# Four residual layers with mixed sequence mixers, MLPs and adaptive modulation

A Trainium2 kernel in raw Bass, and a series of changes to it. Each change is traced through the code, then its result is given.

The activations `x` stay in SBUF while each layer runs a norm, a mixer and an MLP. Weights stream into two staging slots; ScalarE and VectorE split each chunk into a high and a low part (`whi`, `wlo`), and TensorE adds three products per chunk into PSUM. Modulation units run beside the products: GpSimd multiplies a loaded `ada` slot by `cact`, VectorE reduces it into `adacc`, and TensorE turns it into one PSUM column. Each compute engine has a `Lane` whose semaphore counts its marked instructions, and separate counters such as `w_used`, `ada_mult`, `ada_sum` and `ada_col` order the streams. Hardware loops turn these counts into expressions of the loop index.

## The inputs

The reference program's inputs, by name, type and shape:

~~~text
x: float32 [1, 256, 1024]
c: float32 [1, 1024]
ada_w: float32 [2, 1024, 6144]
ada_b: float32 [2, 6144]
norm_mix: float32 [2, 1024]
norm_mlp: float32 [2, 1024]
w_in_ab: float32 [1, 1024, 3584]
conv_w: float32 [1, 3, 512]
hg_norm: float32 [1, 512]
lb_logits: float32 [3, 512]
w_out_ab: float32 [1, 1024, 1024]
w_qkv: float32 [1, 1024, 3072]
q_norm: float32 [1, 64]
k_norm: float32 [1, 64]
w_out_c: float32 [1, 1024, 1024]
mlp_w1: float32 [2, 1024, 4096]
mlp_w2: float32 [2, 4096, 1024]
mix_norm_2: float32 [2, 1024]
mlp_norm_2: float32 [2, 1024]
mlp_w1_2: float32 [2, 1024, 4096]
mlp_w2_2: float32 [2, 4096, 1024]
ssm_log_dt_2: float32 [1, 64]
ssm_a_re_2: float32 [1, 64, 64]
ssm_a_im_2: float32 [1, 64, 64]
ssm_b_re_2: float32 [1, 64, 64, 16]
ssm_b_im_2: float32 [1, 64, 64, 16]
ssm_c_re_2: float32 [1, 64, 16, 64]
ssm_c_im_2: float32 [1, 64, 16, 64]
ssm_d_2: float32 [1, 1024]
ssm_w_glu_2: float32 [1, 1024, 2048]
kv_norm_2: float32 [1024]
w_kvf_2: float32 [1024, 2064]
b_f_2: float32 [16]
attn_wq_2: float32 [1, 1024, 1024]
attn_wo_2: float32 [1, 1024, 1024]
final_norm_2: float32 [1024]
~~~

## The kernel

This version passes the check below. Parts that the changes do not touch are left out, as marked.

~~~python
from contextlib import ExitStack
import numpy as np
import concourse.bass as bass
from concourse import mybir
F32 = mybir.dt.float32
F32R = mybir.dt.float32r
I32 = mybir.dt.int32
ALU = mybir.AluOpType
ACT = mybir.ActivationFunctionType
AX = mybir.AxisListType
P = 128
D = 1024
S = 256
KT = D // P
FF = 4 * D
CW = 2 * P
NB = S // P
EPS = 1e-6
UNITS = 6 * D // P
MLP_CHUNKS = FF // CW
HG_HEADS = 4
HEADS = 16
HD = D // HEADS
ARENA = 24576
GROUPS = 64
GC = 16
NSTATE = 64
TAPS = 8
NJ = S // TAPS
TWO_PI = 2.0 * np.pi
PI_A = 6.28125
PI_B = 0.001935303211212158
PI_C = TWO_PI - PI_A - PI_B
ROUND = 12582912.0
PARAM_COLS = [("c", KT), ("ada_b", 2 * UNITS), ("norm_mix", 2 * KT), ("norm_mlp", 2 * KT), ("lb", 12),
              ("hg_norm", 4), ("conv_w", 12), ("q_norm", 1), ("k_norm", 1), ("mix_norm_2", 2 * KT),
              ("mlp_norm_2", 2 * KT), ("kv_norm_2", KT), ("final_norm_2", KT), ("ssm_d", KT), ("b_f", 1)]
TOTAL = 14 + 4 + 32 + 12 + 4 + 32 + 8 + 32 + 8 + 4 + 4 + 32
class Mark:
    def __init__(self, lane, count, loop):
        self.lane, self.count, self.loop = lane, count, loop
    def value(self):
        if self.loop is None:
            return self.count
        i, per = self.loop
        return i * per + self.count
class Lane:
    def __init__(self, eng, sem):
        self.eng, self.sem, self.n, self.loop = eng, sem, 0, None
    def mark(self, ins):
        ins.then_inc(self.sem, 1)
        self.n += 1
        return Mark(self, self.n, self.loop)
    def wait(self, *marks):
        for m in marks:
            if m is not None:
                self.eng.wait_ge(m.lane.sem, m.value())
    def after(self):
        self.eng.wait_ge(self.sem, Mark(self, self.n, self.loop).value())
    def last(self):
        return Mark(self, self.n, self.loop)
    def then(self):
        self.after()
        return self.eng
def build(nc, p, out, stop=None):
    ctx = ExitStack()
    with ctx:
        def sb(name, shape, dt=F32):
            return ctx.enter_context(nc.sbuf_tensor(name, shape, dt))
        def sem(name):
            return ctx.enter_context(nc.semaphore(name))
# ... lines 72 to 89 left out
        jt = sb("rotate", [P, P])
        zr = sb("zero_r", [P, S], F32R)
        rstd = sb("rstd", [P, S])
        gain = sb("gain", [P, KT])
        small = sb("small", [P, 64])
        arena = sb("arena", [P, ARENA])
        PS = ctx.enter_context(nc.psum_tensor("PS", [P, 4096], F32))
        def bank(b, n=512, w=1):
            return PS[:, b * 512:b * 512 + n]
        V = Lane(nc.vector, sem("vector_done"))
        A = Lane(nc.scalar, sem("scalar_done"))
        T = Lane(nc.tensor, sem("tensor_done"))
        G = Lane(nc.gpsimd, sem("gpsimd_done"))
# ... lines 103 to 110 left out
        ada_sum = sem("ada_sum")
        ada_col = sem("ada_col")
        s_par = sem("params_here")
        s_par2 = sem("params2_here")
        s_x = sem("x_here")
        s_dma = sem("moves")
        s_out = sem("out_written")
        class Loop:
            def __init__(self, count, **per):
                self.count, self.per = count, [per.get(k, 0) for k in "VATG"]
            def __enter__(self):
                self.cm = nc.Fori(0, self.count)
                i = self.cm.__enter__()
                self.n0 = [l.n for l in lanes]
                for l, q in zip(lanes, self.per):
                    l.loop = (i, q)
                return i
            def __exit__(self, *e):
                if e[0] is None:
                    got = [l.n - n for l, n in zip(lanes, self.n0)]
                    assert got == self.per, (got, self.per)
                for l, n, q in zip(lanes, self.n0, self.per):
                    l.loop = None
                    l.n = n + q * self.count
                return self.cm.__exit__(*e)
        par = {}
        off = 0
        PARS = [(n, w) for n, w in PARAM_COLS]
        ptile = sb("params", [P, sum(w for _, w in PARS)])
        for n, w in PARS:
            par[n] = ptile[:, off:off + w]
            off += w
        nc.sync.dma_start(par["c"], p["params"][:, 0:KT]).then_inc(s_par, 16)
        nc.scalar.dma_start(ptile[:, KT:], p["params"][:, KT:]).then_inc(s_par2, 16)
        nc.scalar.dma_start(x[:], p["x"]).then_inc(s_x, 16)
        G.mark(nc.gpsimd.memset(ident[:], 0.0))
        G.mark(G.then().memset(ones[:], 1.0 / D))
        G.mark(G.then().memset(ones_h[:], 1.0 / P))
        G.mark(G.then().memset(blk[:], 0.0))
        G.after()
        G.mark(G.then().memset(blk[0:64, 0:64], 1.0 / HD))
        G.mark(G.then().memset(blk[64:128, 64:128], 1.0 / HD))
        G.mark(G.then().affine_select(out=ident[:], in_=ident[:], compare_op=ALU.not_equal, fill=1.0,
                                       base=0, pattern=[[-1, P]], channel_multiplier=1))
        G.mark(G.then().memset(jt[:], 0.0))
        G.mark(G.then().affine_select(out=jt[:], in_=jt[:], compare_op=ALU.not_equal, fill=-1.0, base=-64,
                                      pattern=[[-1, P]], channel_multiplier=1))
        G.mark(G.then().affine_select(out=jt[:], in_=jt[:], compare_op=ALU.not_equal, fill=1.0, base=64,
                                      pattern=[[-1, P]], channel_multiplier=1))
        G.mark(G.then().memset(eps[:], EPS))
        G.mark(G.then().memset(zero[:], 0.0))
        G.mark(G.then().memset(one[:], 1.0))
        G.mark(G.then().memset(halfpi[:], float(np.pi / 2)))
        consts = G.mark(G.then().memset(zr[:].bitcast(F32), 0.0))
        masks = [arena[:, ARENA - 1024 + n * P:ARENA - 1024 + (n + 1) * P] for n in range(8)]
        G.mark(G.then().memset(arena[:, ARENA - 1024:ARENA], 0.0))
        for lev in range(7):
            c = 2 ** lev
            view = masks[lev].rearrange("p (n a c) -> p n a c", a=2, c=c)
            G.mark(G.then().memset(view[:, :, 1, :], 1.0))
        for lev in range(7):
            c = 2 ** lev
            n = P // (2 * c)
            view = masks[lev].rearrange("p (n r) -> p n r", n=n)
            G.mark(G.then().affine_select(out=view, in_=view, compare_op=ALU.is_ge, fill=0.0, base=0,
                                          pattern=[[-2 * c, n], [0, 2 * c]], channel_multiplier=1))
            G.mark(G.then().affine_select(out=view, in_=view, compare_op=ALU.is_ge, fill=0.0, base=c - 1,
                                          pattern=[[2 * c, n], [0, 2 * c]], channel_multiplier=-1))
        G.mark(G.then().tensor_copy(masks[7], ident[:]))
        nc.tensor.sem_inc(w_used, 2)
        nc.vector.sem_inc(out_free, 2)
        nc.vector.sem_inc(ada_sum, 4)
        nc.tensor.sem_inc(ada_col, 4)
        cact = small[:, 0:KT]
        nc.scalar.wait_ge(s_par, 16)
        silu_c = A.mark(nc.scalar.activation(small[:, 8:16], par["c"], ACT.Sigmoid))
        V.wait(silu_c)
        c_ready = V.mark(nc.vector.tensor_tensor(cact, small[:, 8:16], par["c"], ALU.mult))
        G.wait(c_ready)
        ada_slot = [0, 0, 0, 0]
        state = {"a": 0, "q": 0}
        segments = []
        def ada_units(n, slots, i=None, turns=1):
            a0 = state["a"]
            for u, s in enumerate(slots):
                a = a0 + u if i is None else i * len(slots) + (a0 + u)
                land = ada_slot[s] + 1 if i is None else i + (ada_slot[s] + 1)
                t = ada[:, s, :].rearrange("p (k n) -> p k n", k=KT)
                nc.gpsimd.wait_ge(ada_here[s], land * 16)
                nc.gpsimd.tensor_tensor(t, t, cact.unsqueeze(2).to_broadcast([P, KT, P]),
                                        ALU.mult).then_inc(ada_mult, 1)
            return a0
        def ada_sums(slots, i=None):
            a0 = state["a"]
            for u, s in enumerate(slots):
                a = a0 + u if i is None else i * len(slots) + (a0 + u)
                t = ada[:, s, :].rearrange("p (k n) -> p n k", k=KT)
                nc.vector.wait_ge(ada_mult, a + 1)
                nc.vector.wait_ge(ada_col, a + (5 - len(slots)))
                nc.vector.tensor_reduce(adacc[:, s, :], t, AX.X, ALU.add).then_inc(ada_sum, 1)
        def ada_cols(slots, i=None):
            a0 = state["a"]
            for u, s in enumerate(slots):
                a = a0 + u if i is None else i * len(slots) + (a0 + u)
                nc.tensor.wait_ge(ada_sum, a + 5)
                nc.tensor.matmul(PS[:, bass.ds(a + 6 * 512, 1)] if i is not None
                                 else PS[:, 3072 + a:3073 + a],
                                 adacc[:, s, :], ones_f[:, 0:1], start=True, stop=True,
                                 skip_group_check=True).then_inc(ada_col, 1)
        def ada_advance(slots, turns=1):
            for s in slots:
                ada_slot[s] += turns
            state["a"] += len(slots) * turns
        ones_f = sb("ones_f", [P, 1])
        ones_ready = V.mark(nc.vector.memset(ones_f[:], 1.0))
        T.wait(ones_ready)
        def mod_add(a0, a1):
            nc.vector.wait_ge(ada_col, a1 + 4)
            return V.mark(nc.vector.tensor_tensor(mod[:, a0:a1], PS[:, 3072 + a0:3072 + a1],
                                                  par["ada_b"][:, a0:a1], ALU.add))
        def prep(q, s):
            nc.scalar.wait_ge(w_here[s], q * 8 + (16 - 8 * s))
            nc.scalar.wait_ge(w_used, q + 1)
            for h in range(2):
                c = slice(h * 1024, (h + 1) * 1024)
                nc.scalar.activation(whi[s][:, c], stage[s][:, c], ACT.Copy).then_inc(w_hi_done, 1)
                nc.vector.wait_ge(w_hi_done, q * 2 + (h + 1))
                nc.vector.tensor_tensor(wlo[s][:, c], stage[s][:, c], whi[s][:, c].bitcast(F32),
                                        ALU.subtract).then_inc(w_lo_done, 1)
        def half_ready(q, h):
            nc.tensor.wait_ge(w_lo_done, q * 2 + (h + 1))
# ... lines 242 to 246 left out
                o, c = o_of(t), slice(t * P, (t + 1) * P)
                for k in range(KT):
                    if t == 0 and k == KT // 2:
                        half_ready(q, 1)
                    for n, (w, a) in enumerate(((wh, hh), (wh, hl), (wl, hh))):
                        first, last = k == 0 and n == 0, k == KT - 1 and n == 2
                        if token_major:
                            m = nc.tensor.matmul(o, a[:, k, c], w[:, k, :], start=first, stop=last)
                        else:
                            m = nc.tensor.matmul(o, w[:, k, c], a[:, k, :], start=first, stop=last)
            m.then_inc(w_used, 1)
        def gemm_chunk(q, s, token_major):
            nc.tensor.wait_ge(out_free, q_out(q) + 1)
            up_products(q, s, lambda t: PS[:, s * 512 + t * S:s * 512 + (t + 1) * S], token_major)
        outs = {"n": 0}
        def q_out(q):
            return q - outs["n"]
        def gemm(n, evac, token_major=False, units=(), per=None, last=False):
            per = dict(per or {})
            segments.append((n // 2, 2, tuple(units)))
            q0 = state["q"]
            if units:
                nc.vector.wait_ge(ada_col, state["a"] + 4)
            with Loop(n // 2, **per) as i:
                for s in range(2):
                    q = i * 2 + (q0 + s)
                    half = units[s * len(units) // 2:(s + 1) * len(units) // 2]
                    prep(q + 1, 1 - s)
                    gemm_chunk(q, s, token_major)
                    if s == 0 and units:
                        ada_units(len(units), units, i)
                        ada_sums(units, i)
                    if s == 1 and units:
                        ada_cols(units, i)
                    evac(i, s, q)
            if units:
                ada_advance(units, n // 2)
            state["q"] += n
        def product_ready(lane, q):
            lane.eng.wait_ge(w_used, q + 3)
        def norm(gain_of, shift_cols, same_x=False, split=True):
            sq = arena[:, 0:KT * S].rearrange("p (k t) -> p k t", k=KT)
            sums = PS[:, 7 * 512:7 * 512 + S]
            A.wait(V.last())
            A.wait(T.last())
            V.wait(A.last())
            if not same_x:
                for k in range(KT):
                    m = A.mark(nc.scalar.activation(sq[:, k, :], x[:, k, :], ACT.Square))
                    T.wait(m)
                    mm = nc.tensor.matmul(sums, ones[:], sq[:, k, :], start=k == 0, stop=k == KT - 1)
                summed = T.mark(mm)
            for k in range(KT):
                scaled = A.mark(nc.scalar.activation(xa[:, k, :], x[:, k, :], ACT.Copy,
                                                     scale=gain_of[:, k:k + 1]))
            if not same_x:
                A.wait(summed)
                root = A.mark(nc.scalar.activation(rstd[:, 0:S], sums, ACT.Sqrt, bias=eps[:]))
                V.wait(root)
                V.mark(nc.vector.reciprocal(rstd[:, 0:S], rstd[:, 0:S]))
                V.after()
            V.wait(scaled)
            prods = []
            for k in range(KT):
                prods.append(V.mark(nc.vector.tensor_tensor(xa[:, k, :], xa[:, k, :], rstd[:, 0:S], ALU.mult)))
            if not split:
                return
            for k in range(KT):
                sh = shift_cols[:, k:k + 1] if shift_cols is not None else zero[:]
                A.wait(prods[k])
                hi = A.mark(nc.scalar.activation(hh[:, k, :], xa[:, k, :], ACT.Identity, bias=sh))
                V.wait(hi)
                lo = V.mark(nc.vector.scalar_tensor_tensor(hl[:, k, :], xa[:, k, :], sh,
                                                           hh[:, k, :].bitcast(F32), ALU.add, ALU.subtract))
            T.wait(lo)
        def gain_mod(g, scale_cols):
            V.after()
            V.mark(nc.vector.scalar_tensor_tensor(gain[:], scale_cols, 1.0, g, ALU.add, ALU.mult))
        def split_act(src, k, waits):
            A.wait(waits)
            hi = A.mark(nc.scalar.activation(hh[:, k, :], src, ACT.Copy))
            V.wait(hi)
            return V.mark(nc.vector.tensor_tensor(hl[:, k, :], src, hh[:, k, :].bitcast(F32), ALU.subtract))
        def residual_evac(gate_cols):
            def evac(i, s, q):
                product_ready(V, q)
                for t in range(2):
                    tile = i * 4 + (2 * s + t)
                    xt = x[:, bass.ds(tile, 1), :].rearrange("p a t -> p (a t)")
                    src = PS[:, s * 512 + t * S:s * 512 + (t + 1) * S]
                    g = gate_cols[:, bass.ds(tile, 1)] if gate_cols is not None else one[:]
                    m = nc.vector.scalar_tensor_tensor(xt, src, g, xt, ALU.mult, ALU.add)
                    V.mark(m)
                V.after()
                nc.vector.sem_inc(out_free, 1)
# ... lines 342 to 346 left out
        def mlp(gate_of, units=()):
            q0 = state["q"]
            segments.append((1, 1, ()))
            segments.append((MLP_CHUNKS - 1, 2, tuple(units)))
            segments.append((1, 1, tuple(units)))
            T.wait(V.last())
            for b in range(4):
                for t in range(2):
                    nc.tensor.matmul(PS[:, b * 512 + t * S:b * 512 + (t + 1) * S], zr[:, 0:P], zr[:],
                                     start=t == 0, stop=False, skip_group_check=True)
            def up(q, s):
                up_products(q, s, lambda t: PS[:, 2048 + t * S:2048 + (t + 1) * S], False)
            def hidden(q, waits):
                product_ready(A, q)
                A.wait(waits)
                V.wait(A.mark(nc.scalar.activation(act_a[:], bank(4), ACT.Relu)))
                V.mark(nc.vector.tensor_tensor(act_a[:], act_a[:], act_a[:], ALU.mult))
            def split_hidden(squared, q_before):
                A.wait(squared)
                product_ready(A, q_before)
                V.wait(A.mark(nc.scalar.activation(ah[:], act_a[:], ACT.Copy)))
                return V.mark(nc.vector.tensor_tensor(al[:], act_a[:], ah[:].bitcast(F32), ALU.subtract))
            def down(q, s, lo):
                wh = whi[s][:].rearrange("p (k n) -> p k n", k=2)
                wl = wlo[s][:].rearrange("p (k n) -> p k n", k=2)
                T.wait(lo)
                for kk in range(2):
                    half_ready(q, kk)
                    a_h, a_l = ah[:, kk * S:(kk + 1) * S], al[:, kk * S:(kk + 1) * S]
                    for n in range(KT):
                        c = slice(n * P, (n + 1) * P)
                        for w, a in ((wh, a_h), (wh, a_l), (wl, a_h)):
                            m = nc.tensor.matmul(PS[:, n * S:(n + 1) * S], w[:, kk, c], a, start=False,
                                                 stop=False, skip_group_check=True)
                m.then_inc(w_used, 1)
            prep(q0 + 1, 1)
            up(q0, 0)
            hidden(q0, None)
            relu_n, sq_n = A.n, V.n
            with Loop(MLP_CHUNKS - 1, V=2, A=2) as i:
                q = i * 2 + (q0 + 1)
                lo = split_hidden(Mark(V, sq_n, V.loop), q - 1)
                T.wait(Mark(A, relu_n, A.loop))
                up(q, 1)
                prep(q + 1, 0)
                down(q + 1, 0, lo)
                if units:
                    ada_units(len(units), units, i)
                hidden(q, lo)
                prep(q + 2, 1)
                if units:
                    ada_sums(units, i)
                    ada_cols(units, i)
            if units:
                ada_advance(units, MLP_CHUNKS - 1)
            q = q0 + 2 * MLP_CHUNKS - 1
            lo = split_hidden(V.last(), q - 1)
            if units:
                ada_units(len(units), units)
                ada_sums(units)
            if q + 1 < TOTAL:
                prep(q + 1, 0)
            down(q, 1, lo)
            if units:
                ada_cols(units)
                ada_advance(units)
            state["q"] += 2 * MLP_CHUNKS
            outs["n"] += 2 * MLP_CHUNKS
            product_ready(V, q)
            g = gate_of()
            V.after()
            for n in range(KT):
                V.mark(nc.vector.scalar_tensor_tensor(x[:, n, :], PS[:, n * S:(n + 1) * S],
                                                      g[:, n:n + 1] if g is not None else one[:],
                                                      x[:, n, :], ALU.mult, ALU.add))
            V.after()
        def copy_evac(dst, scale=1.0):
            def evac(i, s, q):
                product_ready(A, q)
                o = dst[:, bass.ds(i * 4 + 2 * s, 2), :]
                A.mark(nc.scalar.activation(o, bank(s).rearrange("p (a t) -> p a t", a=2), ACT.Copy,
                                            scale=scale))
                A.after()
                nc.scalar.sem_inc(out_free, 1)
            return evac
        def copy_evac_tm(dst):
            def evac(i, s, q):
                product_ready(A, q)
                o = dst[:, :, bass.ds(i * 2 * CW + s * CW, CW)]
                A.mark(nc.scalar.activation(o, bank(s).rearrange("p (a t) -> p a t", a=2), ACT.Copy))
                A.after()
                nc.scalar.sem_inc(out_free, 1)
            return evac
        def carve(*sizes):
            o, got = 0, []
            for n in sizes:
                got.append(arena[:, o:o + n])
                o += n
            assert o <= ARENA, o
            return got
        def hgrn(u, vt):
            ab, ac, acth, hq, hf, hg = (u[:, 4 * n:4 * n + 4, :] for n in range(6))
            o = 24 * S + NB * 512
            pre, suf, ql, kl, kk, sc0, sc1, y, t1 = [arena[:, o + n * 1024:o + (n + 1) * 1024] for n in range(9)]
            heads = lambda t: t.rearrange("p (h t) -> p h t", h=HG_HEADS)
            A.wait(V.last())
# ... lines 453 to 459 left out
            for r in range(3):
                V.mark(V.then().tensor_tensor(ex[:, 4 * r:4 * r + 4], lg[:, 4 * r:4 * r + 4], tmp, ALU.subtract))
            A.wait(V.last())
            V.wait(A.mark(nc.scalar.activation(ex, ex, ACT.Exp)))
# ... lines 464 to 481 left out
            def block_scores(key, query, mask, waits):
                T.wait(waits)
                for b in range(NB):
                    for h in range(HG_HEADS):
                        cols = slice(h * S + b * P, h * S + (b + 1) * P)
                        m = nc.tensor.matmul(PS[:, (2 + b) * 512 + h * P:(2 + b) * 512 + (h + 1) * P],
                                             key[:, cols], query[:, cols], start=True, stop=True)
                V.wait(T.mark(m))
                for b, dst in ((0, sc0h[:, :, 0:P]), (1, sc1h)):
                    V.mark(V.then().copy_predicated(
                        dst, mask.bitcast(I32).unsqueeze(1).to_broadcast([P, HG_HEADS, P]),
                        bank(2 + b).rearrange("p (h t) -> p h t", h=HG_HEADS)))
# ... lines 494 to 534 left out
            A.wait(T.mark(m))
            V.wait(A.mark(nc.scalar.activation(kl, PS[:, 1024:2048], ACT.Sqrt, bias=eps[:])))
            V.wait(sig_g)
            V.mark(V.then().reciprocal(kl, kl))
# ... lines 539 to 564 left out
        def attend_out(h, oT, w_s0, w_s1, vt, waits):
            po, pr = HD * (h % 2), h // 2
            o = PS[po:po + HD, (6 + pr % 2) * 512:(6 + pr % 2) * 512 + S]
            T.wait(waits)
            nc.tensor.matmul(o, vt[:, 0, h * HD:(h + 1) * HD], w_s0, start=True, stop=False,
                             skip_group_check=True)
            return T.mark(nc.tensor.matmul(o[:, P:S], vt[:, 1, h * HD:(h + 1) * HD], w_s1, start=False,
                                           stop=True, skip_group_check=True))
        def split_pair(pr, waits):
            return split_act(PS[:, (6 + pr % 2) * 512:(6 + pr % 2) * 512 + S], pr, waits)
        def scores(h, qk, b_of, waits, stop=True):
            po, pr = HD * (h % 2), h // 2
            T.wait(*waits)
            z = bank(b_of)
            nc.tensor.matmul(z[:, 0:P], qk[po:po + HD, pr, 0:P], qk[po:po + HD, 8 + pr, 0:P], start=True,
                             stop=stop, skip_group_check=True)
            return nc.tensor.matmul(z[:, P:P + S], qk[po:po + HD, pr, P:S], qk[po:po + HD, 8 + pr, :],
                                    start=True, stop=stop, skip_group_check=True)
        def stick_breaking(qk, vt, work):
# ... lines 584 to 590 left out
            for n in range(8):
# ... lines 592 to 596 left out
                A.wait(m, freed[n % 2])
                V.wait(A.mark(nc.scalar.activation(rs2[n % 2], bank(2 + n % 2), ACT.Sqrt, bias=eps[:])))
                V.mark(nc.vector.reciprocal(rs2[n % 2], rs2[n % 2]))
                g = par["q_norm"] if n < 4 else par["k_norm"]
                freed[n % 2] = V.mark(V.then().scalar_tensor_tensor(src, src, g, rs2[n % 2], ALU.mult, ALU.mult))
            A.wait(V.last())
            W = P + S
# ... lines 604 to 662 left out
        def glu_evac(sg):
            def evac(i, s, q):
                product_ready(A, q)
                A.wait(V.last())
                V.wait(A.mark(nc.scalar.activation(sg[s], PS[:, s * 512 + S:s * 512 + 2 * S], ACT.Sigmoid)))
                V.mark(nc.vector.tensor_tensor(sg[s], PS[:, s * 512:s * 512 + S], sg[s], ALU.mult))
                xt = x[:, bass.ds(i * 2 + s, 1), :].rearrange("p a t -> p (a t)")
                V.mark(V.then().tensor_tensor(xt, xt, sg[s], ALU.add))
                V.after()
                nc.vector.sem_inc(out_free, 1)
            return evac
        def ssm():
# ... lines 675 to 684 left out
            w0 = GROUPS * 3
            nc.scalar.dma_start(tiny[0][:, 0:w0], ssm_in[:, 0:w0]).then_inc(s_dma, 16)
            nc.scalar.dma_start(rest[:, 0:4096], ssm_in[:, w0:w0 + 4096]).then_inc(s_dma, 16)
            ldt, are, aim = [tiny[0][:, n * 64:(n + 1) * 64] for n in range(3)]
            tn = lambda n: tiny[1][:, n * 64:(n + 1) * 64]
# ... lines 690 to 699 left out
            V.mark(nc.vector.memset(small[64:128, 41:42], -1.0))
            nc.scalar.wait_ge(s_dma, 32)
            nc.vector.wait_ge(s_dma, 32)
            V.wait(A.mark(nc.scalar.activation(dt, ldt, ACT.Exp)))
            V.mark(nc.vector.tensor_tensor(er, are, dt, ALU.mult))
# ... lines 705 to 722 left out
            def cmul(o_r, o_i, a_r, a_i, b_r, b_i):
                V.mark(V.then().tensor_tensor(tt, a_i, b_i, ALU.mult))
                V.mark(nc.vector.tensor_tensor(tu, a_i, b_r, ALU.mult))
                V.mark(V.then().tensor_tensor(o_r, a_r, b_r, ALU.mult))
                V.mark(nc.vector.tensor_tensor(o_i, a_r, b_i, ALU.mult))
                V.mark(V.then().tensor_tensor(o_r, o_r, tt, ALU.subtract))
                V.mark(nc.vector.tensor_tensor(o_i, o_i, tu, ALU.add))
# ... lines 730 to 772 left out
            for g in range(GROUPS):
                m = nc.tensor.matmul(PS[:, 1024 + g * GC:1024 + (g + 1) * GC], big1[:, g * P:(g + 1) * P],
                                     cs[:, g * GC:(g + 1) * GC], start=True, stop=True)
            A.wait(T.mark(m), V.last())
            taps_done = A.mark(nc.scalar.activation(kcol, PS[:, 1024:2048], ACT.Copy))
            V.wait(taps_done)
            V.mark(V.then().memset(big1, 0.0))
            toep = big1.rearrange("p (g i c) -> p g i c", g=GROUPS, i=TAPS)
            moved = [bs, bsw, t1, t2]
            A.wait(V.last())
            for rnd in range(2):
                A.after()
                for n in range(4):
                    rows = (4 * rnd + n + 1) * GC
                    nc.scalar.dma_start(moved[n][0:rows, :], kcol[P - rows:P, :]).then_inc(s_dma, 16)
                nc.scalar.wait_ge(s_dma, 32 + 64 * (rnd + 1))
                for n in range(4):
                    i = 4 * rnd + n
                    rows = (i + 1) * GC
                    A.mark(nc.scalar.activation(toep[0:rows, :, i, :], gc(moved[n])[0:rows], ACT.Copy))
            uc, xs, tmp = rest[:, 0:2048], rest[:, 4096:6144], rest[:, 7168:8192]
            ident32 = ident[0:NJ, 0:NJ]
            vbuf = [tiny[0], tiny[1]]
            A.after()
            V.wait(A.last())
            V.after()
            for kt in range(KT):
                b = 4
                for i in range(TAPS):
                    src = xa[:, kt, :].rearrange("p (j i) -> p i j", i=TAPS)[:, i, :]
                    m = nc.tensor.transpose(PS[0:NJ, 2048 + i * P:2048 + (i + 1) * P], src, ident[:])
                V.wait(T.mark(m))
                vb = vbuf[kt % 2][0:NJ, :]
                V.mark(nc.vector.tensor_copy(
                    vb.rearrange("p (g i c) -> p i g c", g=8, i=TAPS),
                    PS[0:NJ, 2048:3072].rearrange("p (i g c) -> p i g c", i=TAPS, g=8)))
                T.wait(V.last())
                for g in range(8):
                    m = nc.tensor.transpose(PS[:, 3072 + g * NJ:3072 + (g + 1) * NJ],
                                            vb[:, g * P:(g + 1) * P], ident32)
                A.wait(T.mark(m))
                A.mark(nc.scalar.activation(uc[:, kt * 256:(kt + 1) * 256], PS[:, 3072:3328], ACT.Copy))
                T.wait(A.last())
            for g in range(GROUPS):
                m = nc.tensor.matmul(PS[:, g * NJ:(g + 1) * NJ], big2[:, g * P:(g + 1) * P],
                                     uc[:, g * NJ:(g + 1) * NJ], start=True, stop=True)
            z_done = T.mark(m)
            A.wait(z_done)
            A.mark(nc.scalar.activation(xs, PS[:, 0:2048], ACT.Copy))
            T.wait(A.last())
            V.wait(A.last())
            h4 = big2.rearrange("p (g i c) -> p g i c", g=GROUPS, i=TAPS)
            for i in range(TAPS):
                V.mark(V.then().tensor_tensor(gc(kcol), gc(csw), wide(powi[i + 1]), ALU.mult))
                V.mark(nc.vector.tensor_tensor(h4[:, :, i, :], gc(cs), wide(powr[i + 1]), ALU.mult))
                V.mark(V.then().tensor_tensor(h4[:, :, i, :], h4[:, :, i, :], gc(kcol), ALU.subtract))
            xj = xs.rearrange("p (g j) -> p g j", g=GROUPS)
            for lev in range(5):
                s_ = 2 ** lev
                n = NJ - s_
                pr_, pi_ = powr[8 + lev], powi[8 + lev]
                T.wait(V.last())
                for b in range(4):
                    m = nc.tensor.matmul(bank(b), jt[:], xs[:, b * 512:(b + 1) * 512], start=True, stop=True)
                V.wait(T.mark(m))
                jx = PS[:, 0:2048].rearrange("p (g j) -> p g j", g=GROUPS)
                t_ = PS[:, 2048:4096].rearrange("p (g j) -> p g j", g=GROUPS)
                V.mark(V.then().tensor_tensor(t_[:, :, s_:NJ], xj[:, :, 0:n],
                                              pr_.unsqueeze(2).to_broadcast([P, GROUPS, n]), ALU.mult))
                V.mark(V.then().tensor_tensor(xj[:, :, s_:NJ], xj[:, :, s_:NJ], t_[:, :, s_:NJ], ALU.add))
                V.mark(V.then().tensor_tensor(t_[:, :, s_:NJ], jx[:, :, 0:n],
                                              pi_.unsqueeze(2).to_broadcast([P, GROUPS, n]), ALU.mult))
                V.mark(V.then().tensor_tensor(xj[:, :, s_:NJ], xj[:, :, s_:NJ], t_[:, :, s_:NJ], ALU.add))
            T.wait(V.last())
            for g in range(GROUPS):
                nc.tensor.matmul(PS[:, g * NJ:(g + 1) * NJ], big1[:, g * P:(g + 1) * P], uc[:, g * NJ:(g + 1) * NJ],
                                 start=True, stop=False, skip_group_check=True)
                m = nc.tensor.matmul(PS[:, g * NJ + 1:(g + 1) * NJ], big2[:, g * P:(g + 1) * P],
                                     xj[:, g, 0:NJ - 1], start=False, stop=True, skip_group_check=True)
            A.wait(T.mark(m))
            A.mark(nc.scalar.activation(uc, PS[:, 0:2048], ACT.Copy))
            T.wait(A.last())
            V.wait(A.last())
            yt = [act_y[:, 0:S], act_y[:, S:2 * S]]
            done = {}
            for kt in range(KT):
                for g in range(8):
                    m = nc.tensor.transpose(PS[0:NJ, g * P:(g + 1) * P],
                                            uc[:, (kt * 8 + g) * NJ:(kt * 8 + g + 1) * NJ], ident[:])
                V.wait(T.mark(m))
                vb = vbuf[kt % 2][0:NJ, :]
                V.mark(nc.vector.tensor_copy(
                    vb.rearrange("p (i g c) -> p g i c", g=8, i=TAPS),
                    PS[0:NJ, 0:1024].rearrange("p (g i c) -> p g i c", i=TAPS, g=8)))
                T.wait(V.last())
                o = 1024 + (kt % 2) * 512
                for i in range(TAPS):
                    m = nc.tensor.transpose(PS[:, o + i * NJ:o + (i + 1) * NJ],
                                            vb[:, i * P:(i + 1) * P], ident32)
                V.wait(T.mark(m), done.get(kt - 2))
                yk = yt[kt % 2]
                V.mark(nc.vector.scalar_tensor_tensor(
                    yk.rearrange("p (j i) -> p j i", i=TAPS), xa[:, kt, :].rearrange("p (j i) -> p j i", i=TAPS),
                    par["ssm_d"][:, kt:kt + 1], PS[:, o:o + S].rearrange("p (i j) -> p j i", i=TAPS),
                    ALU.mult, ALU.add))
                A.wait(V.last())
# ... lines 879 to 882 left out
        def forget_gates(fw):
# ... lines 884 to 895 left out
            A.mark(A.then().activation(a, a, ACT.Exp, scale=-1.0))
            V.wait(A.mark(A.then().activation(a, a, ACT.Ln, bias=one[0:16, :])))
            V.mark(nc.vector.scalar_tensor_tensor(z, z, 0.0, a, ALU.min, ALU.subtract))
            V.mark(V.then().memset(a, 1.0))
            V.mark(V.then().tensor_tensor_scan(cum, a, z, 0.0, ALU.mult, ALU.add))
            return cum
        def fox(qk, vt, cum, work):
            W = P + S
# ... lines 904 to 912 left out
            G.wait(V.last())
            T.wait(G.mark(G.then().affine_select(out=later, in_=later, compare_op=ALU.is_ge, fill=0.0, base=-1,
                                                  pattern=[[1, P]], channel_multiplier=-1)))
            T.wait(V.last())
# ... lines 917 to 958 left out
        def load_weights():
# ... lines 960 to 963 left out
            def chunk(q_):
                s = None
                return s
            for turns, chunks, slots in segments:
                if len(slots) == 4 and a:
                    sy.wait_ge(ada_sum, a + 4)
                def turn(i):
# ... lines 971 to 973 left out
                    for c in range(max(chunks, 1)):
# ... lines 975 to 981 left out
                        for u, s in units[c * per:(c + 1) * per]:
                            aa = a + u if i is None else i * step_a + (a + u)
                            sy.wait_ge(ada_sum, aa + (5 - len(slots)))
                            src = p["ada"][bass.ds(aa, 1), :, :] if i is not None else p["ada"][aa:aa + 1, :, :]
                            sy.dma_start(ada[:, s, :], src.rearrange("a p n -> (a p) n")).then_inc(ada_here[s], 16)
# ... lines 987 to 998 left out
                a += len(slots) * turns
        def finish(g=None):
            if g is not None:
                norm(g, None, split=False)
                A.wait(V.last())
                nc.scalar.dma_start(out, xa[:]).then_inc(s_out, 16)
            else:
                segments.append((1, 1, ()))
                A.wait(V.last())
                nc.scalar.dma_start(out, x[:]).then_inc(s_out, 16)
            nc.scalar.wait_ge(s_out, 16)
            load_weights()
        slots4, slots2 = (0, 1, 2, 3), (0, 1)
        segments.append((4, 0, slots4))
        with Loop(4) as i:
            ada_units(4, slots4, i)
            ada_sums(slots4, i)
            ada_cols(slots4, i)
        ada_advance(slots4, 4)
# ... lines 1018 to 1021 left out
        mod_add(0, 16)
        A.wait(consts)
        T.wait(consts)
        V.wait(consts)
        gain_mod(par["norm_mix"][:, 0:KT], mod[:, 8:16])
        prep(0, 0)
# ... lines 1028 to 1038 left out
        def gate_mlp0():
            mod_add(40, 72)
            return mod[:, 40:48]
        mlp(gate_mlp0, slots2)
        if stop == "l0":
            return finish()
        gain_mod(par["norm_mix"][:, KT:2 * KT], mod[:, UNITS + 8:UNITS + 16])
        norm(gain, mod[:, UNITS:UNITS + 8])
        u, vt, work = carve(16 * S, NB * D, ARENA - 16 * S - NB * D)
        qk = u.rearrange("p (m t) -> p m t", m=16)
        vt = vt.rearrange("p (b n) -> p b n", b=NB)
        gemm(8, copy_evac(qk), units=slots4, per={"A": 2})
        gemm(4, copy_evac_tm(vt), token_major=True, units=slots4, per={"A": 2})
        mod_add(72, 96)
        stick_breaking(qk, vt, work)
        gemm(4, residual_evac(mod[:, UNITS + 16:UNITS + 24]), per={"V": 4})
        gain_mod(par["norm_mlp"][:, KT:2 * KT], mod[:, UNITS + 32:UNITS + 40])
        norm(gain, mod[:, UNITS + 24:UNITS + 32])
        mlp(lambda: mod[:, UNITS + 40:UNITS + 48])
        if stop == "l1":
            return finish()
        norm(par["mix_norm_2"][:, 0:KT], None)
        ssm()
        gemm(8, glu_evac([act_y[:, 0:S], act_y[:, S:2 * S]]), per={"V": 4, "A": 2})
        if stop == "m2":
            return finish()
        norm(par["mlp_norm_2"][:, 0:KT], None)
        mlp(lambda: None)
        if stop == "l2":
            return finish()
        norm(par["kv_norm_2"], None)
        u, vt, fox_f, work = carve(16 * S, NB * D, 1024, ARENA - 16 * S - NB * D - 1024)
        qk = u.rearrange("p (m t) -> p m t", m=16)
        vt = vt.rearrange("p (b n) -> p b n", b=NB)
        cum = forget_gates(fox_f)
        gemm(4, copy_evac(qk[:, 8:16, :]), per={"A": 2})
        gemm(4, copy_evac_tm(vt), token_major=True, per={"A": 2})
        norm(par["mix_norm_2"][:, KT:2 * KT], None, same_x=True)
        gemm(4, copy_evac(qk[:, 0:8, :], HD ** -0.5), per={"A": 2})
        fox(qk, vt, cum, work)
        gemm(4, residual_evac(None), per={"V": 4})
        norm(par["mlp_norm_2"][:, KT:2 * KT], None)
        mlp(lambda: None)
        finish(par["final_norm_2"])
def tiles(w):
    k, n = w.shape
    return w.reshape(k // P, P, n // CW, CW).transpose(2, 1, 0, 3).reshape(n // CW, P, -1)
def row_tiles(w):
    return w.reshape(-1, 2, P, D).transpose(0, 2, 1, 3).reshape(-1, P, 2 * D)
def mlp_tiles(w1, w2):
    a, b = tiles(w1), row_tiles(w2)
    mixed = np.stack([a[1:], b[:-1]], axis=1).reshape(-1, P, 2 * D)
    return [a[:1], mixed, b[-1:]]
def cols(v):
    v = np.asarray(v)
    return v.reshape(-1, P).T
def layout(i):
    g = {k: np.asarray(v) for k, v in i.items()}
    w_in = g["w_in_ab"][0]
    c5 = D // 2
# ... lines 1099 to 1101 left out
    kvf = g["w_kvf_2"]
    parts = [tiles(np.concatenate(order, axis=1)), tiles(g["w_out_ab"][0])]
    parts += mlp_tiles(g["mlp_w1"][0], g["mlp_w2"][0])
    parts += [tiles(qkv), tiles(g["w_out_c"][0])]
# ... lines 1106 to 1109 left out
    parts += mlp_tiles(g["mlp_w1_2"][1], g["mlp_w2_2"][1])
    w = np.concatenate(parts)
    ada = g["ada_w"].reshape(2, KT, P, UNITS, P).transpose(0, 3, 2, 1, 4).reshape(2 * UNITS, P, D)
    x = g["x"][0].T.reshape(KT, P, S).transpose(1, 0, 2)
    both = lambda v: np.tile(v, 2)[:, None]
    pv = {"c": cols(g["c"]), "ada_b": cols(g["ada_b"]), "norm_mix": cols(g["norm_mix"]),
# ... lines 1116 to 1119 left out
          "ssm_d": cols(g["ssm_d_2"]), "b_f": np.tile(g["b_f_2"], P // HEADS)[:, None]}
# ... lines 1121 to 1131 left out
def kernel(**inputs):
    import concourse.bacc as bacc
    from concourse.bass_utils import run_bass_kernel_spmd
    nc = bacc.Bacc("TRN2", target_bir_lowering=False, num_devices=1)
    arrays = layout(inputs)
    p = {k[3:]: nc.dram_tensor(k, v.shape, F32, kind="ExternalInput").ap() for k, v in arrays.items()}
    out = nc.dram_tensor("out_0", (P, KT, S), F32, kind="ExternalOutput").ap()
    build(nc, p, out)
    r = run_bass_kernel_spmd(nc, [arrays], core_ids=[0])
    y = r.results[0]["out_0"]
    return np.ascontiguousarray(y.transpose(2, 1, 0).reshape(1, S, D))
~~~

## The check

Each version is built for the chip and then run in the instruction-level simulator with its race detector on. The run must end, and the outputs must be finite and agree with the reference within bounds. A version can fail by a data race (a PSUM bank conflict among them), a semaphore race, a deadlock, NaN or inf, wrong values, a read of memory that it has not written, or a refusal by the build. The simulator fills memory that was never written with NaN and refuses most reads of bytes that still belong to an earlier tile.

## Change 1, to the kernel above

This one passes the check and is taken as given; some later changes start from it.

~~~diff
--- before.py
+++ after.py
@@ -823,9 +823,9 @@
             V.wait(A.last())
             h4 = big2.rearrange("p (g i c) -> p g i c", g=GROUPS, i=TAPS)
             for i in range(TAPS):
-                V.mark(V.then().tensor_tensor(gc(kcol), gc(csw), wide(powi[i + 1]), ALU.mult))
+                V.mark(V.then().tensor_tensor(gc(t1), gc(csw), wide(powi[i + 1]), ALU.mult))
                 V.mark(nc.vector.tensor_tensor(h4[:, :, i, :], gc(cs), wide(powr[i + 1]), ALU.mult))
-                V.mark(V.then().tensor_tensor(h4[:, :, i, :], h4[:, :, i, :], gc(kcol), ALU.subtract))
+                V.mark(V.then().tensor_tensor(h4[:, :, i, :], h4[:, :, i, :], gc(t1), ALU.subtract))
             xj = xs.rearrange("p (g j) -> p g j", g=GROUPS)
             for lev in range(5):
                 s_ = 2 ** lev
@@ -1060,8 +1060,6 @@
         norm(par["mix_norm_2"][:, 0:KT], None)
         ssm()
         gemm(8, glu_evac([act_y[:, 0:S], act_y[:, S:2 * S]]), per={"V": 4, "A": 2})
-        if stop == "m2":
-            return finish()
         norm(par["mlp_norm_2"][:, 0:KT], None)
         mlp(lambda: None)
         if stop == "l2":
~~~

## Change 2, on top of change 1

This one passes the check and is taken as given; a later change starts from it.

~~~diff
--- before.py
+++ after.py
@@ -265,8 +265,6 @@
             per = dict(per or {})
             segments.append((n // 2, 2, tuple(units)))
             q0 = state["q"]
-            if units:
-                nc.vector.wait_ge(ada_col, state["a"] + 4)
             with Loop(n // 2, **per) as i:
                 for s in range(2):
                     q = i * 2 + (q0 + s)
~~~

## Change 3, on top of change 2

~~~diff
--- before.py
+++ after.py
@@ -265,6 +265,8 @@
             per = dict(per or {})
             segments.append((n // 2, 2, tuple(units)))
             q0 = state["q"]
+            if units:
+                nc.vector.wait_ge(ada_col, state["a"] + 4)
             with Loop(n // 2, **per) as i:
                 for s in range(2):
                     q = i * 2 + (q0 + s)
@@ -399,9 +401,6 @@
                 ada_advance(units, MLP_CHUNKS - 1)
             q = q0 + 2 * MLP_CHUNKS - 1
             lo = split_hidden(V.last(), q - 1)
-            if units:
-                ada_units(len(units), units)
-                ada_sums(units)
             if q + 1 < TOTAL:
                 prep(q + 1, 0)
             down(q, 1, lo)
~~~

The wait on `ada_col` before the loop in `gemm` is put back, and the calls of `ada_units` and `ada_sums` after the loop in `mlp` are removed, with `ada_cols` and `ada_advance` kept. Two things are to be checked: whether `ada_sum` reaches every value that `ada_cols` and `load_weights` wait for, and whether `ada_mult` agrees with the unit numbers that later `ada_sums` calls use.

`ada_sum` starts at 4 and gains 1 per reduce in `ada_sums`. In `mlp(gate_mlp0, slots2)` the loop's 15 trips cover 30 units and the tail owns 2 more; `mod_add(40, 72)` takes these 32, so the tail's units are 70 and 71. With the tail's reduces gone, `ada_sum` stands at 74, while after `down` TensorE waits in `ada_cols` for `a + 5`, which is 75.

Nobody can add the missing 1. `load_weights` counts the tail's two units from `segments`, so before the next four-slot segment it waits for `ada_sum` at 72 + 4 = 76. The tail's `prep(q + 1, 0)` needs that segment's first chunk, so ScalarE waits on `w_here[0]` and VectorE behind it on `w_hi_done`. Only VectorE increments `ada_sum`, and its next `ada_sums` lies past this wait. The circle is closed.

`ada_mult` is short as well: it stays at 70, while the next `gemm` adds 4 in its first trip and unit 74 waits for 75. VectorE stops in `prep` before it gets there.

Verdict: it deadlocks.

Result: the version deadlocked.

~~~text
DeadlockException: Deadlock detected!
simulate(): machine quiescent with 44 timeline(s) still parked — deadlock:
  core 0 I-1804: parked on SemWait { wait: SyncWait { sync_type: semaphore, id: 104, ant_name: Some("w_here0"), wait_mode: sem_ge_imm, wait_value: Some(416), wait_reg: None }, receive_overhead_ns: 4 }
  core 0 I-1807: parked on SemWait { wait: SyncWait { sync_type: semaphore, id: 106, ant_name: Some("w_hi_done"), wait_mode: sem_ge_imm, wait_value: Some(101), wait_reg: None }, receive_overhead_ns: 7 }
  core 0 I-1810: parked on DeviceAcquire { device: Engine { engine: DVE, component: WAIT_STAGE }, role: OTHER, parts: DeviceParts { mask: 65535, mode: 0 } }
  core 0 I-1863: parked on DeviceAcquire { device: Engine { engine: PE, component: WAIT_STAGE }, role: OTHER, parts: DeviceParts { mask: 65535, mode: 0 } }
[cut]
~~~

## Change 4, on top of change 1

~~~diff
--- before.py
+++ after.py
@@ -408,6 +408,8 @@
                 prep(q + 1, 0)
             down(q, 1, lo)
             if units:
+                ada_units(len(units), units)
+                ada_sums(units)
                 ada_cols(units)
                 ada_advance(units)
             state["q"] += 2 * MLP_CHUNKS
~~~

In the tail of `mlp`, calls of `ada_units` and `ada_sums` are added after `down`, and the calls before `prep` remain. Two things are to be checked: whether each load of an `ada` slot is multiplied by `cact` exactly once before the sum that `ada_cols` reads from `adacc`, and whether the counts of `ada_mult` and `ada_sum` match the unit numbers that their waiters assume.

Both tail calls of `ada_units` run before `ada_advance(units)`, so both use the same `ada_slot[s] + 1` and wait on `ada_here[s]` for the same load. In the second call that wait is already met. The instruction works in place, `nc.gpsimd.tensor_tensor(t, t, ...)`, so the second multiply of slot 0 reads what the first one wrote.

GpSimd waits for no `ada_mult` in between. The Trainium skill's GPSIMD Engine Reference states that completion gates only what waits on the semaphore and does not hold back the next Pool instruction. The tail's units are 70 and 71, since `mod_add(40, 72)` closes this `mlp`. The load of unit 71 waited for `ada_sum` at 71 + 3 = 74, which covers multiplies through unit 69. Unit 70's multiply is uncovered, so the read of the `ada` slot races with its write.

The counts break too: `ada_mult` ends at 74 instead of 72 and `ada_sum` at 78 instead of 76, and the slot is scaled by `cact` twice. The race comes first, at the first extra multiply.

Verdict: it fails with a data race.

Result: the version failed with a data race.

~~~text
RaceCondition: Single-core race (core 0)
READ(ada_stage) without proper synchronization with prior op WRITE(ada_stage) which is Pool instruction #118, but this READ is only synchronized with Pool instructions through #117.
Prior Instruction I-1804 :  PL TensorTensor wait:S[ada_here0]>=416 out=[dt.float32@ada_stage_set:[[4096, 128], [1, 1024]]] in=[dt.float32@ada_stage_set:[[4096, 128], [1, 1024]], dt.float32@small_set:[[64, 128], [1, 8], [0, 128]]] op=AluOpType.mult  update:S[ada_mult]++1
Current Instruction I-1873 :  PL TensorTensor wait:S[ada_here0]>=416 out=[dt.float32@ada_stage_set:[[4096, 128], [1, 1024]]] in=[dt.float32@ada_stage_set:[[4096, 128], [1, 1024]], dt.float32@small_set:[[64, 128], [1, 8], [0, 128]]] op=AluOpType.mult  update:S[ada_mult]++1
~~~

## Change 5, on top of change 1

~~~diff
--- before.py
+++ after.py
@@ -844,8 +844,9 @@
                                               pi_.unsqueeze(2).to_broadcast([P, GROUPS, n]), ALU.mult))
                 V.mark(V.then().tensor_tensor(xj[:, :, s_:NJ], xj[:, :, s_:NJ], t_[:, :, s_:NJ], ALU.add))
             T.wait(V.last())
+            nc.tensor.wait_ge(s_dma, 32 + 16 * TAPS)
             for g in range(GROUPS):
-                nc.tensor.matmul(PS[:, g * NJ:(g + 1) * NJ], big1[:, g * P:(g + 1) * P], uc[:, g * NJ:(g + 1) * NJ],
+                nc.tensor.matmul(PS[:, g * NJ:(g + 1) * NJ], toep[:, g, :, :], uc[:, g * NJ:(g + 1) * NJ],
                                  start=True, stop=False, skip_group_check=True)
                 m = nc.tensor.matmul(PS[:, g * NJ + 1:(g + 1) * NJ], big2[:, g * P:(g + 1) * P],
                                      xj[:, g, 0:NJ - 1], start=False, stop=True, skip_group_check=True)
~~~

Before the output matmuls of `ssm`, TensorE now waits on `s_dma`, and the stationary operand is written as `toep[:, g, :, :]` instead of a slice of `big1`. Two things are to be checked: whether the increments of `s_dma` issued by then reach `32 + 16 * TAPS`, and whether `toep[:, g, :, :]` names the same columns in the same order, in a shape that `matmul` accepts.

`s_dma` gains 16 per DMA. Two loads at the head of `ssm` give 32, and the `rnd` loop issues 2 × 4 DMAs, which give 128 more. The sum is 160, and `32 + 16 * TAPS` with `TAPS` = 8 is 160. ScalarE itself waits for `32 + 64 * (rnd + 1)`, also 160 at `rnd` = 1, before its last four copies into `toep`. TensorE has since waited on `A.last()` after the copy into `xs`, so the new wait finds its value present and closes no circle.

`toep` is `big1.rearrange("p (g i c) -> p g i c", g=GROUPS, i=TAPS)` with 64 groups, 8 taps and 16 channels. `toep[:, g, :, :]` starts at column 128g and takes 8 steps of 16, each a run of 16: columns 128g to 128g + 127 in order, exactly the old slice. The Trainium skill's SBUF page describes an operand as a partition dim followed by step and count pairs along the partition; here the 8 steps of 16 and the runs of 16 join into one contiguous run, so the extra dim still delivers 128 stationary columns. Bytes, order and output `PS[:, g * NJ:(g + 1) * NJ]` are unchanged.

Verdict: it passes the check.

Result: the version passed the check.
